# Piecewise loading of each layer's last expert pair, with its own semaphores and adjusted load counts

A Trainium2 kernel in raw Bass, reviewed for correctness before it was run.

## The reference

~~~python
import jax, jax.numpy as jnp
from jax import lax
import numpy as np
D_MODEL = 1024
BATCH = 1
SEQ = 256
DEPTH = 2
CHUNK = 64
HEAD_DIM = 64
A_HEADS = 8
A_WIDTH = A_HEADS * HEAD_DIM
A_LEFT_CHUNKS = 8
A_BAND = (A_LEFT_CHUNKS + 1) * CHUNK
REL_CLIP = 256
POOL_WINDOWS = (2, 4, 8, 16)
POOL_GROUPS = 4
POOL_GROUP_DIM = 128
B_WIDTH = POOL_GROUPS * POOL_GROUP_DIM
C_HEADS = 4
C_QK_WIDTH = C_HEADS * 2 * HEAD_DIM
C_V_DIM = 2 * HEAD_DIM
C_WIDTH = C_HEADS * C_V_DIM
Q_BLOCK = 128
ROPE_THETA = 500000.0
ROPE_DIM = HEAD_DIM // 4
N_BRANCH = 3
IN_SIZES = [A_WIDTH] * 3 + [B_WIDTH] + [C_QK_WIDTH] * 2 + [C_WIDTH] + [D_MODEL] * N_BRANCH
D_IN = sum(IN_SIZES)
N_EXPERTS = 64
TOP_K = 8
N_GROUPS = 8
TOPK_GROUPS = 4
EXPERT_DIM = 256
ROUTED_SCALE = 2.5
DISPATCH_BLOCK = 128
DN_ALPHA = (2 * DEPTH) ** 0.25
DN_BETA = (8 * DEPTH) ** -0.25
LN_EPS = 1e-5
RMS_EPS = 1e-5
kernel_name = "hybrid_chunk_causal_moe_trunk"
def layer_norm(x, g, b):
    x32 = x.astype(jnp.float32)
    mu = jnp.mean(x32, axis=-1, keepdims=True)
    var = jnp.mean(jnp.square(x32 - mu), axis=-1, keepdims=True)
    return ((x32 - mu) * lax.rsqrt(var + LN_EPS)).astype(x.dtype) * g + b
def rope_tables(seq, dtype):
    inv = ROPE_THETA ** (-jnp.arange(0, ROPE_DIM, 2, dtype=jnp.float32) / ROPE_DIM)
    ang = jnp.arange(seq, dtype=jnp.float32)[:, None] * inv[None, :]
    return jnp.cos(ang).astype(dtype), jnp.sin(ang).astype(dtype)
def apply_partial_rope(x, cos, sin):
    half = ROPE_DIM // 2
    x1, x2, rest = x[..., :half], x[..., half:ROPE_DIM], x[..., ROPE_DIM:]
    c = cos[:, None, None, :]
    s = sin[:, None, None, :]
    return jnp.concatenate([x1 * c - x2 * s, x2 * c + x1 * s, rest], axis=-1)
def chunked_relpos_attention(q, k, v, rel_bias):
    B, S = q.shape[:2]
    nc = S // CHUNK
    shp = (B, nc, CHUNK, A_HEADS, HEAD_DIM)
    qc = q.reshape(shp)
    pad = ((0, 0), (A_LEFT_CHUNKS, 0), (0, 0), (0, 0), (0, 0))
    kp = jnp.pad(k.reshape(shp), pad)
    vp = jnp.pad(v.reshape(shp), pad)
    band_shape = (B, nc, A_BAND, A_HEADS, HEAD_DIM)
    kb = jnp.stack([kp[:, j:j + nc] for j in range(A_LEFT_CHUNKS + 1)], axis=2).reshape(band_shape)
    vb = jnp.stack([vp[:, j:j + nc] for j in range(A_LEFT_CHUNKS + 1)], axis=2).reshape(band_shape)
    s = jnp.einsum('bcqhd,bckhd->bhcqk', qc, kb).astype(jnp.float32) * (HEAD_DIM ** -0.5)
    qpos = A_LEFT_CHUNKS * CHUNK + jnp.arange(CHUNK)
    kpos = jnp.arange(A_BAND)
    rel = jnp.clip(qpos[:, None] - kpos[None, :], -REL_CLIP, REL_CLIP) + REL_CLIP
    bias = rel_bias[:, rel].astype(jnp.float32)
    valid = (jnp.arange(nc)[:, None] + kpos[None, :] // CHUNK) >= A_LEFT_CHUNKS
    s = jnp.where(valid[None, None, :, None, :], s + bias[None, :, None], -jnp.inf)
    p = jax.nn.softmax(s, axis=-1).astype(v.dtype)
    o = jnp.einsum('bhcqk,bckhd->bcqhd', p, vb)
    return o.reshape(B, S, A_WIDTH)
def multiscale_pool_mixer(u, pool_w, pool_scale):
    B, S, _ = u.shape
    ug = u.reshape(B, S, POOL_GROUPS, POOL_GROUP_DIM).astype(jnp.float32)
    csp = jnp.pad(jnp.cumsum(ug, axis=1), ((0, 0), (1, 0), (0, 0), (0, 0)))
    t = jnp.arange(S)
    pooled = []
    for g, w in enumerate(POOL_WINDOWS):
        hi = csp[:, 1:, g]
        lo = jnp.pad(csp[:, :S + 1 - w, g], ((0, 0), (w - 1, 0), (0, 0)))
        cnt = jnp.minimum(t + 1, w).astype(jnp.float32)[None, :, None]
        pooled.append((hi - lo) / cnt)
    mixed = (jnp.stack(pooled, axis=2) - ug).astype(u.dtype)
    y = jnp.einsum('bsgc,gcd->bsgd', mixed, pool_w).reshape(B, S, B_WIDTH)
    return y * pool_scale
def differential_attention(q, k, v, lam, lambda_init, subln_g, cos, sin):
    B, S = q.shape[:2]
    q = apply_partial_rope(q, cos, sin) * (HEAD_DIM ** -0.5)
    k = apply_partial_rope(k, cos, sin)
    nqb = S // Q_BLOCK
    qb = jnp.moveaxis(q.reshape(B, nqb, Q_BLOCK, C_HEADS, 2, HEAD_DIM), 1, 0)
    k_chunk = jnp.arange(S) // CHUNK
    def one_block(args):
        qblk, i = args
        s = jnp.einsum('bqhcd,bkhcd->bhcqk', qblk, k).astype(jnp.float32)
        q_chunk = (i * Q_BLOCK + jnp.arange(Q_BLOCK)) // CHUNK
        mask = k_chunk[None, :] <= q_chunk[:, None]
        p = jax.nn.softmax(jnp.where(mask, s, -jnp.inf), axis=-1)
        attn = (p[:, :, 0] - lam * p[:, :, 1]).astype(v.dtype)
        return jnp.einsum('bhqk,bkhe->bqhe', attn, v)
    o = lax.map(one_block, (qb, jnp.arange(nqb)))
    o = jnp.moveaxis(o, 0, 1).reshape(B, S, C_HEADS, C_V_DIM)
    o32 = o.astype(jnp.float32)
    o = (o32 * lax.rsqrt(jnp.mean(o32 * o32, axis=-1, keepdims=True) + RMS_EPS)).astype(v.dtype) * subln_g
    return (o * (1.0 - lambda_init)).reshape(B, S, C_WIDTH)
def hybrid_mixer(x, layer_idx, w_in, rel_bias, pool_w, pool_scale, lambda_q1, lambda_k1,
                 lambda_q2, lambda_k2, subln_g, w_branch_a, w_branch_b, w_branch_c, w_out, cos, sin):
    B, S, _ = x.shape
    z = x @ w_in
    bounds = [int(v) for v in np.cumsum(IN_SIZES)[:-1]]
    qa, ka, va, ub, qc, kc, vc, ga, gb, gc = jnp.split(z, bounds, axis=-1)
    a_shape = (B, S, A_HEADS, HEAD_DIM)
    ya = chunked_relpos_attention(qa.reshape(a_shape), ka.reshape(a_shape), va.reshape(a_shape), rel_bias)
    yb = multiscale_pool_mixer(ub, pool_w, pool_scale)
    lambda_init = 0.8 - 0.6 * float(np.exp(-0.3 * layer_idx))
    lam = (jnp.exp(jnp.sum(lambda_q1.astype(jnp.float32) * lambda_k1.astype(jnp.float32)))
           - jnp.exp(jnp.sum(lambda_q2.astype(jnp.float32) * lambda_k2.astype(jnp.float32)))
           + lambda_init)
    c_shape = (B, S, C_HEADS, 2, HEAD_DIM)
    yc = differential_attention(qc.reshape(c_shape), kc.reshape(c_shape),
                                vc.reshape(B, S, C_HEADS, C_V_DIM), lam, lambda_init, subln_g, cos, sin)
    merged = (jax.nn.sigmoid(ga) * (ya @ w_branch_a)
              + jax.nn.sigmoid(gb) * (yb @ w_branch_b)
              + jax.nn.sigmoid(gc) * (yc @ w_branch_c))
    return merged @ w_out
def route(x_flat, router_w, router_bias):
    n = x_flat.shape[0]
    scores = jax.nn.sigmoid((x_flat @ router_w).astype(jnp.float32))
    choice = scores + router_bias.astype(jnp.float32)
    grp = choice.reshape(n, N_GROUPS, N_EXPERTS // N_GROUPS)
    grp_score = jnp.sum(lax.top_k(grp, 2)[0], axis=-1)
    _, top_groups = lax.top_k(grp_score, TOPK_GROUPS)
    gmask = jnp.sum(jax.nn.one_hot(top_groups, N_GROUPS), axis=1) > 0
    emask = jnp.repeat(gmask, N_EXPERTS // N_GROUPS, axis=1)
    _, idx = lax.top_k(jnp.where(emask, choice, -jnp.inf), TOP_K)
    w = jnp.take_along_axis(scores, idx, axis=-1)
    w = w / jnp.sum(w, axis=-1, keepdims=True) * ROUTED_SCALE
    return idx, w.astype(x_flat.dtype)
def routed_experts(x_flat, idx, wts, w_gate_up, w_down):
    n, d = x_flat.shape
    nk = n * TOP_K
    e = idx.reshape(nk)
    tok = jnp.arange(nk, dtype=jnp.int32) // TOP_K
    gate = wts.reshape(nk)
    order = jnp.argsort(e)
    e_s, tok_s, gate_s = e[order], tok[order], gate[order]
    counts = jnp.zeros((N_EXPERTS,), jnp.int32).at[e].add(1)
    padded = (counts + DISPATCH_BLOCK - 1) // DISPATCH_BLOCK * DISPATCH_BLOCK
    start = jnp.cumsum(counts) - counts
    pend = jnp.cumsum(padded)
    pstart = pend - padded
    dest = pstart[e_s] + (jnp.arange(nk, dtype=jnp.int32) - start[e_s])
    nb = (nk + DISPATCH_BLOCK - 1) // DISPATCH_BLOCK + N_EXPERTS
    rows = nb * DISPATCH_BLOCK
    row_tok = jnp.full((rows,), n, jnp.int32).at[dest].set(tok_s)
    row_gate = jnp.zeros((rows,), gate.dtype).at[dest].set(gate_s)
    blk_expert = jnp.minimum(
        jnp.searchsorted(pend, jnp.arange(nb, dtype=jnp.int32) * DISPATCH_BLOCK, side='right'),
        N_EXPERTS - 1)
    x_pad = jnp.concatenate([x_flat, jnp.zeros((1, d), x_flat.dtype)], axis=0)
    def one_block(args):
        t, g, ex = args
        h = x_pad[t] @ w_gate_up[ex]
        h = jax.nn.silu(h[:, :EXPERT_DIM]) * h[:, EXPERT_DIM:]
        return (h @ w_down[ex]) * g[:, None]
    y = lax.map(one_block, (row_tok.reshape(nb, DISPATCH_BLOCK),
                            row_gate.reshape(nb, DISPATCH_BLOCK), blk_expert))
    out = jnp.zeros((n + 1, d), y.dtype).at[row_tok].add(y.reshape(rows, d))
    return out[:n]
def shared_expert(x_flat, w_gate_up, w_down):
    h = x_flat @ w_gate_up
    return (jax.nn.silu(h[:, :EXPERT_DIM]) * h[:, EXPERT_DIM:]) @ w_down
def setup_inputs(seed: int = 0) -> dict:
    key = jax.random.key(seed)
    ks = jax.random.split(key, 24)
    L, D, E, F = DEPTH, D_MODEL, N_EXPERTS, EXPERT_DIM
    def nrm(k, shape, scale):
        return jax.random.normal(k, shape, jnp.float32) * scale
    return {
        "x": nrm(ks[0], (BATCH, SEQ, D), 1.0),
        "w_in": nrm(ks[1], (L, D, D_IN), D ** -0.5),
        "rel_bias": nrm(ks[2], (L, A_HEADS, 2 * REL_CLIP + 1), 0.2),
        "pool_w": nrm(ks[3], (L, POOL_GROUPS, POOL_GROUP_DIM, POOL_GROUP_DIM), POOL_GROUP_DIM ** -0.5),
        "pool_scale": 1.0 + nrm(ks[4], (L, B_WIDTH), 0.05),
        "lambda_q1": nrm(ks[5], (L, HEAD_DIM), 0.1),
        "lambda_k1": nrm(ks[6], (L, HEAD_DIM), 0.1),
        "lambda_q2": nrm(ks[7], (L, HEAD_DIM), 0.1),
        "lambda_k2": nrm(ks[8], (L, HEAD_DIM), 0.1),
        "subln_g": 1.0 + nrm(ks[9], (L, C_V_DIM), 0.05),
        "w_branch_a": nrm(ks[10], (L, A_WIDTH, D), A_WIDTH ** -0.5),
        "w_branch_b": nrm(ks[11], (L, B_WIDTH, D), B_WIDTH ** -0.5),
        "w_branch_c": nrm(ks[12], (L, C_WIDTH, D), C_WIDTH ** -0.5),
        "w_out": nrm(ks[13], (L, D, D), D ** -0.5 * DN_BETA),
        "ln1_g": 1.0 + nrm(ks[14], (L, D), 0.05),
        "ln1_b": nrm(ks[15], (L, D), 0.02),
        "router_w": nrm(ks[16], (L, D, E), D ** -0.5),
        "router_bias": nrm(ks[17], (L, E), 0.01),
        "expert_w_gate_up": nrm(ks[18], (L, E, D, 2 * F), D ** -0.5),
        "expert_w_down": nrm(ks[19], (L, E, F, D), F ** -0.5 * DN_BETA),
        "shared_w_gate_up": nrm(ks[20], (L, D, 2 * F), D ** -0.5),
        "shared_w_down": nrm(ks[21], (L, F, D), F ** -0.5 * DN_BETA),
        "ln2_g": 1.0 + nrm(ks[22], (L, D), 0.05),
        "ln2_b": nrm(ks[23], (L, D), 0.02),
    }
def reference(x, w_in, rel_bias, pool_w, pool_scale, lambda_q1, lambda_k1, lambda_q2, lambda_k2,
              subln_g, w_branch_a, w_branch_b, w_branch_c, w_out, ln1_g, ln1_b, router_w, router_bias,
              expert_w_gate_up, expert_w_down, shared_w_gate_up, shared_w_down, ln2_g, ln2_b):
    B, S, D = x.shape
    cos, sin = rope_tables(S, x.dtype)
    for l in range(DEPTH):
        h = hybrid_mixer(x, l, w_in[l], rel_bias[l], pool_w[l], pool_scale[l],
                         lambda_q1[l], lambda_k1[l], lambda_q2[l], lambda_k2[l], subln_g[l],
                         w_branch_a[l], w_branch_b[l], w_branch_c[l], w_out[l], cos, sin)
        x = layer_norm(DN_ALPHA * x + h, ln1_g[l], ln1_b[l])
        xf = x.reshape(B * S, D)
        idx, wts = route(xf, router_w[l], router_bias[l])
        y = (routed_experts(xf, idx, wts, expert_w_gate_up[l], expert_w_down[l])
             + shared_expert(xf, shared_w_gate_up[l], shared_w_down[l]))
        x = layer_norm(DN_ALPHA * x + y.reshape(B, S, D), ln2_g[l], ln2_b[l])
    return x
_drawn_inputs = setup_inputs
def setup_inputs(seed=0):
    import zlib
    import numpy as np
    out = dict(_drawn_inputs(seed))
    spreads = {}
    factors = {}
    for name, (base, spread) in spreads.items():
        noise = np.random.default_rng([zlib.crc32(name.encode()), seed]).standard_normal(out[name].shape)
        drawn = base * np.exp(spread * noise) if base else spread * noise
        out[name] = __import__('jax').numpy.asarray(drawn.astype(out[name].dtype))
    for name, factor in factors.items():
        out[name] = (out[name] * factor).astype(out[name].dtype)
    return out
~~~

## The kernel before

This version passed the check below.

Parts that the change does not touch are left out, as marked.

~~~python
from collections import namedtuple
from contextlib import ExitStack
import concourse.bass as bass
from concourse import mybir
F32 = mybir.dt.float32
F32R = mybir.dt.float32r
BF16 = mybir.dt.bfloat16
I32 = mybir.dt.int32
ALU = mybir.AluOpType
ACT = mybir.ActivationFunctionType
AX = mybir.AxisListType.X
P = 128
D = 1024
KD = D // P
S = 256
TT = S // P
L = 2
CHUNK = 64
WIDTH = 512
KW = WIDTH // P
NE = 64
PAIRS = NE // 2
FE = 256
KF = FE // P
SLOTS = 64
HALF = SLOTS // TT
WIDE = 3
WIDE_GROUPS = 8
ROUNDS = P // HALF
GROUPS = 8
TOPK_GROUPS = 4
ROUTED_SCALE = 2.5
ALPHA = (2 * L) ** 0.25
LN_EPS = 1e-5
RMS_EPS = 1e-5
REL_CLIP = 256
NEG = -1e30
POOL_WINDOWS = (2, 4, 8, 16)
ROPE_THETA = 500000.0
ROPE_DIM = 16
ROPE_ROWS = CHUNK + ROPE_DIM
CONST = {}
CONST_COLS = 0
for _name, _width in (("ident", P), ("cos", S), ("sin", S), ("mask", S), ("iota", HALF),
                      ("earlier", GROUPS * GROUPS), ("ones", P), ("ramp", 4 * 16), ("rounds", ROUNDS - 1), ("token", 1), ("tokens", P), ("before", P)):
    CONST[_name] = (CONST_COLS, CONST_COLS + _width)
    CONST_COLS += _width
Z_BLOCKS = [("va", 1024), ("qa", 0), ("ka", 512), ("qc", 2048), ("kc", 2560), ("vc", 3072), ("ub", 1536),
            ("ga", 3584), ("ga", 4096), ("gb", 4608), ("gb", 5120), ("gc", 5632), ("gc", 6144)]
BLOCKS = ([("z", b) for b in range(9)] + [("branch", 0)] + [("z", 9), ("z", 10), ("branch", 1)]
          + [("z", 11), ("z", 12), ("branch", 2), ("out", 0), ("out", 1), ("shared_up", 0), ("shared_down", 0)])
NB = len(BLOCKS)
WBUFS = 3
UNITS = 8
FIRST_UP = 14
def unit(i):
    return i // 4, (i % 4) // 2, i % 2
def plan():
    sc = lambda i: [("scores", i, 0), ("scores", i, 1)]
    tr = lambda i: [("turn", i, j) for j in range(2 if unit(i)[0] == 0 else 1)]
    after = {
        6: sc(0) + sc(1), 8: tr(0) + tr(1) + sc(2) + sc(3),
        10: [("pv", 0, 0), ("pv", 1, 0)] + tr(2) + tr(3),
        12: [("pv", 2, 0), ("pv", 3, 0)] + sc(4) + sc(5), 14: tr(4) + tr(5) + sc(6) + sc(7),
        16: [("pv", 4, 0), ("pv", 5, 0)] + tr(6) + tr(7),
        17: [("pv", 6, 0), ("pv", 7, 0)] + [("branch", 0, j) for j in range(4)], 18: [("pool", 0, 0), ("pool", 1, 0)],
        19: [("rms", 0, 0), ("rms", 1, 0)],
        21: [("branch", 1, j) for j in range(4)], 25: [("branch", 2, j) for j in range(4)],
    }
    tasks = [("xt", 0, g) for g in range(4)]
    for u in range(2 * len(Z_BLOCKS)):
# ... lines 72 to 74 left out
PLAN = plan()
NT = len(PLAN)
INDEX = {task: n for n, task in enumerate(PLAN)}
RING = 8
FIRST_WIDE, LAST_WIDE = INDEX["z", 2, 0], INDEX["branch", 2, 0]
# ... lines 80 to 93 left out
BANK_AT = rotation()
WIDE_LAST = [[t for t in PLAN[:LAST_WIDE] if BANK_AT[0, t][0] == b][-1] for b in range(4, RING)]
CHUNKS = []
# ... lines 97 to 99 left out
NC = len(CHUNKS)
CHUNK_AT = {c: n for n, c in enumerate(CHUNKS)}
LAST_TASK = [("z", 2 * b + h, 0) if kind == "z" else ("branch", b, 2 * h + 1) for kind, b, h in CHUNKS if kind != "out"]
AFTER_TASK = {task: n + WBUFS for n, task in enumerate(LAST_TASK) if n + WBUFS < NC}
def low_tasks():
    at = {}
    for task, n in AFTER_TASK.items():
        first = INDEX[task]
        last = first
        while last + 1 < NT and PLAN[last + 1][0] not in ("z", "branch", "xt"):
            last += 1
        inside = [PLAN[k] for k in range(first, last + 1) if PLAN[k][0] == "scores" and PLAN[k][2] == 1]
        long = [PLAN[k] for k in range(first, last + 1) if PLAN[k] == ("rms", 0, 0)]
        at[inside[0] if inside else long[0] if long else PLAN[last]] = n
    return at
LOW_AT = low_tasks()
assert len(LOW_AT) == len(AFTER_TASK)
BLOCK_OF_Z = {b: n for n, (kind, b) in enumerate(BLOCKS) if kind == "z"}
BLOCK_OF = {(kind, b): n for n, (kind, b) in enumerate(BLOCKS) if kind != "z"}
Group = namedtuple("Group", "m base width half")
def gathers(width):
    return [(k,) for k in range(KD)] if width == WIDE else [(2 * q, 2 * q + 1) for q in range(KD // 2)]
def gathers_in(step, width, following):
    if following is None:
        return (), ()
    if following.width == WIDE:
        return (((0, 1), (2,)), ((3, 4), (5,)), ((6,), (7,)))[step]
    if width == WIDE:
        return (((0,), (1,)), ((2,), ()), ((3,), ()))[step]
    return (((0,), (1,)), ((2,), (3,)))[step]
def build(nc, x, w_in, rel_bias, pool_w, pool_scale, lambda_q1, lambda_k1, lambda_q2, lambda_k2, subln_g,
          w_branch_a, w_branch_b, w_branch_c, w_out, ln1_g, ln1_b, router_w, router_bias,
          expert_w_gate_up, expert_w_down, shared_w_gate_up, shared_w_down, ln2_g, ln2_b, consts, lambda_init,
          out):
    with ExitStack() as ctx:
        def sb(name, shape, dt=F32):
            return ctx.enter_context(nc.sbuf_tensor(name, shape, dt))
        def sem(name):
            return ctx.enter_context(nc.semaphore(name))
# ... lines 139 to 142 left out
        subln_sb = sb("subln_sb", [P, L])
        router_sb = sb("router_sb", [P, KD, NE])
        rbias_sb = sb("rbias_sb", [P, L, NE])
        before_b = sb("before_b", [P, P], BF16)
        ones_b = sb("ones_b", [P, P], BF16)
# ... lines 148 to 173 left out
        def region(name, size):
            first = (nc.sbuf_base + 31) // 32 * 32
            sb(name, [P, size // 4])
            return lambda n, offset, shape, dt=F32: nc.alloc_sbuf_tensor_at(n, shape, dt, offset=first + offset)
        KB = 1024
        place = region("weights_region", 48 * KB)
        gu_c = place("gu_c", 0, [P, 2, KD, 2 * FE])
        dn_a = place("dn_a", 32 * KB, [P, 2, KF, D])
        w_hi = [place(f"w_hi{n}", 16 * n * KB, [P, KD, S], F32R) for n in range(WBUFS)]
        w_lo = [place(f"w_lo{n}", (16 * n + 8) * KB, [P, KD, S], F32R) for n in range(WBUFS)]
# ... lines 184 to 189 left out
        ring_w = place("ring_w", 0, [P, 2, 4096])
        dn_c = place("dn_c", 0, [P, 2, KF, D])
        xe_odd = place("xe_odd", 16 * KB, [P, KD, 2 * WIDE * SLOTS])
        x_t = place("x_t", 24 * KB, [P, KD, S])
# ... lines 194 to 198 left out
        y_lo = place("y_lo", 12 * KB, [P, D], F32R)
        score = place("score", 12 * KB, [P, TT, NE])
        choice = place("choice", 12 * KB + 512, [P, TT, NE])
        replaced = place("replaced", 13 * KB, [P, TT, NE])
        sel = place("sel", 13 * KB + 512, [P, TT, NE])
        top = place("top", 14 * KB, [P, TT * GROUPS, 8])
        beats = place("beats", 14 * KB + 512, [P, TT, GROUPS, GROUPS])
        ties = place("ties", 15 * KB, [P, TT, GROUPS, GROUPS])
        sh_silu = sb("sh_silu", [P, KF, S])[:]
        sh_t = sb("sh_t", [P, KF, S])[:]
        arena_at = (nc.sbuf_base + 31) // 32 * 32
        arena = sb("arena", [P, 20480])
# ... lines 211 to 223 left out
        gu_b = view(0, 2, KD, 2 * FE)
        dn_b = view(8192, 2, KF, D)
        gu_a = view(12288, 2, KD, 2 * FE)
        xe_t = [xe_even[:], xe_odd[:]]
        gu = [gu_a, gu_b, gu_c[:]]
        dn = [dn_a[:], dn_b, dn_c[:]]
        qa_t, ka_t, va = view(0, KW, S), view(1024, KW, S), view(2048, TT, WIDTH)
        qc_t, kc_t, vc = view(3072, KW, S), view(4096, KW, S), view(5120, TT, WIDTH)
# ... lines 232 to 247 left out
        banks = [ctx.enter_context(nc.psum_tensor(f"bank{n}", [P, 512], F32)) for n in range(8)]
# ... lines 249 to 251 left out
        PICKED = 480
        bank_picks = banks[4][:, PICKED:PICKED + 2 * WIDE]
        def const(name):
            a, b = CONST[name]
            return cst[:, a:b]
        ident = const("ident")
        x_in = [sem(f"x_in{t}") for t in range(TT)]
        const_in = sem("const_in")
        first_in = [sem(f"first_in{c}") for c in range(2)]
        small_in = sem("small_in")
        params_in = sem("params_in")
        bias_in = sem("bias_in")
        ln_in = sem("ln_in")
        block_in = [sem("block_in0"), sem("block_in1")]
        gu_in = [sem(f"gu_in{n}") for n in range(3)]
        dn_in = [sem(f"dn_in{n}") for n in range(3)]
        out_done = sem("out_done")
        bank_ready = sem("bank_ready")
        bank_free = [sem(f"bank_free{n}") for n in range(RING)]
        setup_done = sem("setup_done")
        x_hi_ready = sem("x_hi_ready")
        y_hi_ready_of = [sem(f"y{n}_hi_ready") for n in "abc"]
        y_lo_ready_of = [sem(f"y{n}_lo_ready") for n in "abc"]
        w_hi_ready = sem("w_hi_ready")
        first_high_ready = sem("first_high_ready")
        first_low_ready = sem("first_low_ready")
        w_lo_ready = sem("w_lo_ready")
        lam_ready = sem("lam_ready")
        lam_exp = sem("lam_exp")
        bias_masked = sem("bias_masked")
        max_ready = sem("max_ready")
        exp_ready = sem("exp_ready")
# ... lines 284 to 316 left out
        xe_ready = sem("xe_ready")
        up_done = sem("up_done")
        silu_ready = sem("silu_ready")
        hid_clear = sem("hid_clear")
# ... lines 321 to 325 left out
        onehot_t_ready = sem("onehot_t_ready")
        y_done = sem("y_done")
        y_hi_ready = sem("y_hi_ready")
        y_ready = sem("y_ready")
        combined = sem("combined")
        acc_done = sem("acc_done")
        dve_step = sem("dve_step")
        loads_cleared = sem("loads_cleared")
        def at(l, task):
            return (l * NT + INDEX[task], *BANK_AT[l, task])
# ... lines 336 to 344 left out
        def more_rounds(eng, l):
            eng.wait_ge(count_ready, l + 1)
            more = eng.value_load(count_i[0:1, l:l + 1], min_val=0, max_val=ROUNDS - 1)
            return eng.snap(more).with_bounds(min_val=0, max_val=ROUNDS - 1)
        def x_tile(t, j):
            return t[:, 4 * (j % 2):4 * (j % 2) + 4, P * (j // 2):P * (j // 2) + P]
# ... lines 351 to 358 left out
            if kind == "out":
                return ring_w[:, BLOCK_OF[kind, b] % 2, :].rearrange("p (k n) -> p k n", k=KD)[:, KW * h:KW * h + KW, :]
            return ring_w[:, BLOCK_OF[kind, b] % 2, :].rearrange("p (k n) -> p k n", k=KW)[:, :, WIDTH * h:WIDTH * h + WIDTH]
        def chunk_part(buffers, n):
            part = buffers[n % WBUFS][:]
            return part if CHUNKS[n][0] == "z" else part.rearrange("p (k a) n -> p k (a n)", k=KW)
        HALVES = PAIRS // 2
        SHORT_FROM = WIDE * WIDE_GROUPS + 2
        IN_LONG = SHORT_FROM // 3 + 1
        assert SHORT_FROM % 3 == 2 and SHORT_FROM % 2 == 0 and SHORT_FROM < PAIRS
        def short_steps(more):
            return more * HALVES + (HALVES - SHORT_FROM // 2)
        def short_loops(more):
            return more * (HALVES // 2) + (HALVES - SHORT_FROM // 2 - 1) // 2
        def loads_before(l, shorts, slot):
            return l * (IN_LONG - 1) if slot == 2 else l * IN_LONG + shorts
        def triple(start, l, g):
            return Group(start - 4 * l + g, 4 * start + 16 * l + KD * g, WIDE, g % 2)
        def double(start, l, t, half):
            return Group(start - 4 * l + WIDE_GROUPS + t, 4 * start + 16 * l + KD * WIDE_GROUPS + KD // 2 * t, 2, half)
        def norm_std(act, l, which, t):
            act.wait_ge(var_ready, TT * (2 * l + which) + t + 1)
            nc.scalar.activation(std[:, t:t + 1], mean_var[:, t, 1:2], ACT.Sqrt,
                                 bias=eps[:, 0:1]).then_inc(std_ready, 1)
        def load_ln(eng, l, which):
            g, b = ((ln1_g, ln1_b), (ln2_g, ln2_b))[which]
            eng.dma_start(ln_gb[which][:, 0, :], g[l].partition_broadcast(P)).then_inc(ln_in, 16)
            eng.dma_start(ln_gb[which][:, 1, :], b[l].partition_broadcast(P)).then_inc(ln_in, 16)
        def load_bias(eng, l):
            head = 2 * REL_CLIP + 1
            rows = bass.AP(tensor=rel_bias.tensor, offset=rel_bias.offset + l * 8 * head + REL_CLIP - P + 1,
# ... lines 390 to 396 left out
        def _(sp):
# ... lines 398 to 402 left out
            def load_block(l, n):
                kind, b = BLOCKS[n]
                slot, before = n % 2, n - 2
                bl = l if before >= 0 else l - 1
                before %= NB
# ... lines 408 to 414 left out
                if kind == "z":
                    c = Z_BLOCKS[b][1]
                    dst = ring_w[:, slot, :].rearrange("p (k n) -> p k n", k=KD)
                    src = w_in[l, :, c:c + WIDTH].rearrange("(k p) n -> p k n", p=P)
                    if (l, n) == (0, 0):
                        for c, ks in enumerate((slice(0, KW), slice(KW, KD))):
                            sp.dma_start(dst[:, ks, 0:S], src[:, ks, 0:S]).then_inc(first_in[c], 16)
                        dst, src = dst[:, :, S:], src[:, :, S:]
                elif kind == "branch":
                    dst = ring_w[:, slot, :].rearrange("p (k n) -> p k n", k=KW)
                    src = (w_branch_a, w_branch_b, w_branch_c)[b][l].rearrange("(k p) n -> p k n", p=P)
                elif kind == "out":
                    dst = ring_w[:, slot, :].rearrange("p (k n) -> p k n", k=KD)
                    src = w_out[l, :, 512 * b:512 * b + 512].rearrange("(k p) n -> p k n", p=P)
                elif kind == "shared_up":
                    dst = ring_w[:, slot, :]
                    src = shared_w_gate_up[l].rearrange("(p k) n -> p (k n)", k=KD)
                else:
                    dst = ring_w[:, slot, 0:KF * D].rearrange("p (k n) -> p k n", k=KF)
                    src = shared_w_down[l].rearrange("(k p) n -> p k n", p=P)
                sp.dma_start(dst, src).then_inc(block_in[slot], 16)
            def load_up(l, slot, pair):
                sp.dma_start(gu[slot], expert_w_gate_up[l, bass.ds(2 * pair, 2)]
                             .rearrange("e (p k) n -> p e k n", k=KD)).then_inc(gu_in[slot], 16)
            def load_down(l, slot, pair):
                sp.dma_start(dn[slot], expert_w_down[l, bass.ds(2 * pair, 2)]
                             .rearrange("e (p k) n -> p e k n", k=KF)).then_inc(dn_in[slot], 16)
            def load_after(l, slot, pair, used):
                sp.wait_ge(up_done, used)
                sp.sem_inc(loads_cleared, 1)
                load_up(l, slot, pair)
                sp.wait_ge(y_done, 2 * used)
                sp.sem_inc(loads_cleared, 1)
                load_down(l, slot, pair)
            def load_consts():
                sp.dma_start(cst[:, P:], consts[:, P:CONST["before"][0]]).then_inc(const_in, 16)
                sp.dma_start(before_in, consts[:, CONST["before"][0]:]).then_inc(const_in, 16)
            def load_smalls():
                for l in range(L):
                    for n, vec in enumerate((lambda_q1, lambda_k1, lambda_q2, lambda_k2)):
                        sp.dma_start(lam_in[:, l, n, :], vec[l].partition_broadcast(P)).then_inc(small_in, 16)
                    sp.dma_start(rbias_sb[:, l, :], router_bias[l].partition_broadcast(P)).then_inc(small_in, 16)
                    with nc.allow_non_contiguous_dma(reason="a few hundred words, once"):
                        sp.dma_start(pool_s_sb[:, l], pool_scale[l].rearrange("(g p) -> p g", p=P)).then_inc(small_in, 16)
                        sp.dma_start(subln_sb[:, l:l + 1], subln_g[l].rearrange("(p a) -> p a", a=1)).then_inc(small_in, 16)
            def swap_halves(l, i):
                src = (qc_t, kc_t)[i]
                for h in range(2):
                    wait_evac(sp, l, ("z", (6, 8)[i] + h, 0))
                if i:
# ... lines 465 to 470 left out
            for l in range(L):
# ... lines 472 to 494 left out
                load_block(l, NB - 1)
                sp.wait_ge(h_ready, 2 * TT * (l + 1))
                load_down(l, 0, 0)
                load_up(l, 2, 2)
                sp.wait_ge(shared_up_done, 2 * (l + 1))
                load_down(l, 2, 2)
                more = more_rounds(sp, l)
                with sp.Fori(0, SHORT_FROM // 3 - 1) as i:
                    for u in range(3):
                        load_after(l, u, 3 * i + 3 + u, 2 * start + 3 * i + u + 1)
                for n in range(SHORT_FROM - 2, SHORT_FROM):
                    load_after(l, n % 3, n, 2 * start + n - 2)
                if l + 1 < L:
                    sp.wait_ge(y_done, 2 * (2 * start + SHORT_FROM - 2))
                    load_block(l + 1, 0)
                with sp.Fori(0, short_steps(more)) as i:
                    pair = 2 * ((i + SHORT_FROM // 2) & (HALVES - 1))
                    for u in range(2):
                        load_after(l, u, pair + u, 2 * (i + start) + SHORT_FROM + u - 1)
                if l + 1 < L:
                    sp.wait_ge(acc_done, 2 * TT * (l + 1))
                    load_block(l + 1, 1)
                start = start + more * HALVES + HALVES
            for t in range(TT):
                for h in range(2):
                    cols = slice(512 * h, 512 * h + 512)
                    sp.wait_ge(normed, 2 * TT * (L - 1) + 2 * t + h + 1)
                    for c in range(TT):
                        sp.dma_start(out[0, P * c + CHUNK * t:P * c + CHUNK * t + CHUNK, cols],
                                     x_tok[CHUNK * c:CHUNK * c + CHUNK, t, cols]).then_inc(out_done, 16)
            sp.wait_ge(out_done, 16 * 2 * TT * TT)
        @block.gpsimd
        def _(pool):
            for l in range(L):
                pool.wait_ge(bias_in, 16 * (l + 1))
                pool.memset(bias_rev[0:CHUNK, :, 0:CHUNK], NEG).then_inc(bias_masked, 1)
                for task in PLAN:
# ... lines 532 to 536 left out
                    W = P * (qt + 1)
# ... lines 538 to 548 left out
        def _(act):
            def split_high(l, n):
                kind, b, h = CHUNKS[n]
                block = BLOCK_OF_Z[b] if kind == "z" else BLOCK_OF[kind, b]
                if (l, n) == (0, 0):
                    for c in range(2):
                        ks = slice(KW * c, KW * c + KW)
                        act.wait_ge(first_in[c], 16)
                        nc.scalar.copy(chunk_part(w_hi, n)[:, ks, :], chunk_in(n)[:, ks, :]
                                       ).then_inc((first_high_ready, w_hi_ready)[c], 1)
                    return
# ... lines 560 to 568 left out
            for l in range(L):
# ... lines 570 to 667 left out
                def gather_out(g, q):
# ... lines 669 to 671 left out
                    nc.scalar.copy(xe_t[g.half][:, ks[0]:ks[-1] + 1, 0:cols],
                                   bank_gather[q % 2][:, 0:len(ks) * cols].rearrange("p (c n) -> p c n", c=len(ks))
                                   ).then_inc(xe_ready, 1)
                def pair_step(n, g, odd, step, following=None, last=False):
                    bank_up, bank_other = (bank_even, bank_odd)[::-1 if odd else 1]
                    act.wait_ge(up_done, n + 1)
                    nc.scalar.activation(hid[:], bank_up[:, 0:FE], ACT.Silu).then_inc(silu_ready, 1)
                    if last and not odd and l + 1 < L:
# ... lines 680 to 687 left out
                    for h in range(2):
                        act.wait_ge(y_done, 2 * n + h + 1)
                        nc.scalar.activation(y_hi[:, 512 * h:512 * h + 512], (bank_other, bank_up)[h][:], ACT.Identity,
                                             scale=slot_info[:, step, 0:1]).then_inc(y_hi_ready, 1)
# ... lines 692 to 728 left out
        def _(dve):
# ... lines 730 to 737 left out
            def setup():
# ... lines 739 to 744 left out
                v.memset(eps[:, 0:1], LN_EPS).then_inc(setup_done, 1)
                v.memset(slot_of[:, :, ROUNDS * NE:], -float(S)).then_inc(setup_done, 1)
                v.memset(eps[:, 1:2], RMS_EPS).then_inc(setup_done, 1)
                dve.wait_ge(setup_done, 6)
# ... lines 749 to 928 left out
            def later_rounds(l):
# ... lines 930 to 933 left out
                settle()
                v.tensor_scalar(count_i[:, l:l + 1], count_f[:], 0.0, None, ALU.add).then_inc(count_ready, 1)
                for r in range(1, ROUNDS):
                    step(v.tensor_scalar(slot_of[:, :, r * NE:(r + 1) * NE], slot_of[:, :, 0:NE], float(-HALF * r), None,
# ... lines 938 to 948 left out
            for l in range(L):
                for task in PLAN:
# ... lines 951 to 972 left out
                    elif kind == "scores":
                        branch, qt, g = unit(i)
                        W = P * (qt + 1)
# ... lines 976 to 1091 left out
                def picked(g, behind, col, gate_col, width):
# ... lines 1093 to 1098 left out
                    gates(gate_col, width)
                def pair_step(n, g, odd, step, combined_before, last=False):
                    bank_up, bank_other = (bank_even, bank_odd)[::-1 if odd else 1]
                    dve.wait_ge(gate_s_ready, g.m + 1)
                    dve.wait_ge(silu_ready, n + 1)
                    v.tensor_tensor(hid[:], hid[:], bank_up[:, FE:2 * FE], ALU.mult).then_inc(hid_ready, 1)
                    dve.wait_ge(hid_turned, n + 1)
                    v.tensor_copy(hid_t[:], bank_up[:, 0:FE].rearrange("p (k n) -> p k n", k=KF)).then_inc(hid_t_ready, 1)
                    if combined_before is not None:
                        dve.wait_ge(combined, combined_before)
                    v.tensor_scalar(onehot_t[:], const("tokens"), slot_info[:, step, 1:2], None, ALU.is_equal).then_inc(onehot_t_ready, 1)
                    for h in range(2):
                        if last and h == 1:
# ... lines 1112 to 1162 left out
        def _(pe):
# ... lines 1164 to 1221 left out
            for l in range(L):
                for task in PLAN:
# ... lines 1224 to 1283 left out
                    elif kind == "scores":
                        branch, qt, g = unit(i)
                        W = P * (qt + 1)
# ... lines 1287 to 1303 left out
                    elif kind == "pv":
# ... lines 1305 to 1307 left out
                        if i in (0, 4):
                            first = 0 if branch == 0 else 10
                            wait_evac(pe, l, ("z", first, 0))
                            wait_evac(pe, l, ("z", first + 1, 0))
                        for m in range(4 if branch == 0 else 2):
                            for kt in range(qt + 1):
# ... lines 1314 to 1332 left out
                    elif kind == "branch":
# ... lines 1334 to 1342 left out
                        for c in range(2):
                            cols = slice(P * (2 * (j % 2) + c), P * (2 * (j % 2) + c) + P)
                            for k in range(KW):
                                for a, w in ((0, 0), (0, 1), (1, 0)):
                                    ins = mm(b[:, S * c:S * c + S], w_parts[a][:, k, cols],
                                             (y_hi_of, y_lo_of)[w][i][:, k, :], start=(k == 0 and a + w == 0),
                                             stop=(k == KW - 1 and a == 1))
                    elif kind == "router":
                        ins = route_tile(l, 1)
                    elif kind == "rank":
                        pe.wait_ge(sel_ready, l + 1)
                        if l == 0:
                            pe.wait_ge(setup_done, 6)
                        mm(b[:, 0:NE], before_b[:], sel_b[:, 0, :], start=True, stop=True)
                        mm(b[:, NE:2 * NE], before_b[:], sel_b[:, 1, :], start=True, stop=True)
                        mm(b[:, 2 * NE:3 * NE], ones_b[:], sel_b[:, 0, :], start=True, stop=True)
                        ins = mm(b[:, 3 * NE:4 * NE], ones_b[:], sel_b[:, 1, :], start=True, stop=True)
                    ins.then_inc(bank_ready, 1)
                    if l and task == ("xt", 0, 0):
# ... lines 1362 to 1385 left out
                def gather(g, q):
                    if q == 0:
                        pe.wait_ge(s_ready, g.m + 1 + l)
                    if q >= 2:
                        pe.wait_ge(xe_ready, g.base + q - 1)
                    cols = 2 * g.width * SLOTS
                    for c, k in enumerate(gathers(g.width)[q]):
                        slots_of = bank_gather[q % 2][:, cols * c:cols * c + cols].rearrange("p (e t s) -> p e t s", t=TT, s=HALF)
                        for t in range(TT):
                            picked = onehot[:, t, 0:cols // TT].rearrange("p (e s) -> p e s", s=HALF)
                            for part in (xg_hi, xg_lo):
                                ins = mm(slots_of[:, :, t, :], part[:, t, k, :], picked, start=(t == 0 and part is xg_hi),
# ... lines 1398 to 1410 left out
                def down_shared(t, h):
                    n = BLOCK_OF["shared_down", 0]
                    pe.wait_ge(sh_ready, 2 * l + t + 1)
                    for k in range(KF):
                        ins = mm(acc[t][h][:], sh_t[:, k, P * t:P * t + P],
                                 ring_w[:, n % 2, D * k + 512 * h:D * k + 512 * h + 512],
                                 start=(k == 0), stop=(k == KF - 1))
                    return ins
                def scatter(t, half, part):
                    rows = slice(SLOTS * t, SLOTS * t + SLOTS)
                    return mm(acc[t][half][:], onehot_t[rows, :], part[rows, 512 * half:512 * half + 512],
                              start=False, stop=True, skip_group_check=True)
                def combine(half):
                    for part in (y_hi, y_lo):
                        for t in range(TT):
                            ins = scatter(t, half, part)
                    return ins
                def pair_step(n, g, odd, step, slot, loads, following=None, first=False):
                    bank_up, bank_other = (bank_even, bank_odd)[::-1 if odd else 1]
                    early, late = gathers_in(step, g.width, following)
                    pe.wait_ge(gu_in[slot], 16 * loads)
                    if not first:
                        pe.wait_ge(y_ready, 2 * n - 1)
                    for k in range(KD):
                        if step == 0:
                            per = KD // len(gathers(g.width))
                            if k % per == 0:
                                pe.wait_ge(xe_ready, g.base + k // per + 1)
                        for e in range(2):
                            c = SLOTS * (2 * step + e)
                            ins = mm(bank_up[SLOTS * e:SLOTS * e + SLOTS, :], xe_t[g.half][:, k, c:c + SLOTS],
                                     gu[slot][:, e, k, :], start=(k == 0), stop=(k == KD - 1))
                    ins.then_inc(up_done, 1)
                    for q in early:
                        gather(following, q)
                    if not first:
                        pe.wait_ge(y_ready, 2 * n)
                        pe.wait_ge(onehot_t_ready, n)
                        combine(0)
                        for q in late:
                            gather(following, q)
                    pe.wait_ge(hid_ready, n + 1)
                    for k in range(KF):
                        ins = nc.tensor.transpose(bank_up[:, P * k:P * k + P], hid[:, k::KF], ident)
                    ins.then_inc(hid_turned, 1)
                    if first:
                        for q in late:
                            gather(following, q)
                    else:
                        combine(1).then_inc(combined, 1)
                    pe.wait_ge(hid_t_ready, n + 1)
                    pe.wait_ge(dn_in[slot], 16 * loads)
                    for h in range(2):
                        for k in range(KF):
                            for q in range(2 * TT):
                                c = SLOTS * (q % 2) + HALF * (q // 2)
                                ins = mm((bank_other, bank_up)[h][HALF * q:HALF * q + HALF, :], hid_t[:, k, c:c + HALF],
                                         dn[slot][:, q % 2, k, 512 * h:512 * h + 512], start=(k == 0), stop=(k == KF - 1))
                        ins.then_inc(y_done, 1)
                by_bank = {at(l, task)[1]: task for task in PLAN}
                pe.wait_ge(xg_hi_ready, TT * (l + 1))
                pe.wait_ge(xg_lo_ready, TT * (l + 1))
                for b in (0, 3):
                    wait_evac(pe, l, by_bank[b])
                block_ready(l, BLOCK_OF["shared_down", 0])
                for q in range(4):
                    ins = down_shared(q // 2, q % 2)
                    gather(triple(start, l, 0), 2 * q)
                    gather(triple(start, l, 0), 2 * q + 1)
# ... lines 1480 to 1482 left out
                for n in range(WIDE * WIDE_GROUPS):
                    g, step = divmod(n, WIDE)
                    following = triple(start, l, g + 1) if g + 1 < WIDE_GROUPS else double(start, l, 0, 0)
                    pair_step(2 * start + n, triple(start, l, g), n % 2, step, n % 3, loads_before(l, shorts, n % 3) + n // 3 + 1,
                              following, first=n == 0)
                for u in range(2):
                    n = WIDE * WIDE_GROUPS + u
                    pair_step(2 * start + n, double(start, l, 0, 0), u, u, n % 3, loads_before(l, shorts, n % 3) + n // 3 + 1,
                              double(start, l, 1, 1))
                more = more_rounds(pe, l)
                with pe.Fori(0, short_loops(more)) as i:
                    for u in range(4):
                        t = 2 * i + 1 + u // 2
                        pair_step(2 * start + 4 * i + SHORT_FROM + u, double(start, l, t, (1 + u // 2) % 2), u % 2, u % 2, u % 2,
                                  loads_before(l, shorts, u % 2) + 2 * i + u // 2 + IN_LONG + 1,
                                  double(start, l, t + 1, u // 2))
                shorts = shorts + short_steps(more)
                start = start + more * HALVES + HALVES
                for u in range(2):
                    pair_step(2 * start - 2 + u, double(start - HALVES, l, 3, 1), u, u, u, loads_before(l + 1, shorts, u))
                pe.wait_ge(onehot_t_ready, 2 * start)
                pe.wait_ge(y_ready, 4 * start - 1)
                for half in range(2):
                    for part, ready in ((y_hi, y_hi_ready), (y_lo, y_ready)):
                        if half:
                            pe.wait_ge(ready, 4 * start)
                        for t in range(TT):
                            ins = scatter(t, half, part)
                            if part is y_lo:
                                ins.then_inc(acc_done, 1)
def _constants():
    import numpy as np
    c = np.zeros((P, CONST_COLS), np.float32)
    def put(name, value):
        a, b = CONST[name]
# ... lines 1518 to 1520 left out
    inv = np.float32(ROPE_THETA) ** (-np.arange(0, ROPE_DIM, 2, dtype=np.float32) / np.float32(ROPE_DIM))
    ang = np.arange(S, dtype=np.float32)[:, None] * inv[None, :].astype(np.float32)
    cos, sin = np.ones((P, S), np.float32), np.zeros((P, S), np.float32)
    for base in (0, CHUNK):
# ... lines 1525 to 1533 left out
    put("mask", mask)
    put("iota", np.arange(HALF)[None, :])
    put("rounds", HALF * np.arange(1.0, ROUNDS)[None, :])
    g = np.arange(GROUPS)
    put("earlier", (g[None, :] < g[:, None]).astype(np.float32).reshape(1, -1))
    put("before", (p[:, None] < p[None, :]).astype(np.float32))
    put("ones", 1.0)
    put("token", 1.0 + p[:, None])
    put("tokens", 1.0 + np.arange(P)[None, :])
    t = np.arange(16)
    put("ramp", np.concatenate([w / np.minimum(t + 1, w) for w in POOL_WINDOWS]).astype(np.float32)[None, :])
    return c
_INS = ["x", "w_in", "rel_bias", "pool_w", "pool_scale", "lambda_q1", "lambda_k1", "lambda_q2", "lambda_k2",
        "subln_g", "w_branch_a", "w_branch_b", "w_branch_c", "w_out", "ln1_g", "ln1_b", "router_w", "router_bias",
        "expert_w_gate_up", "expert_w_down", "shared_w_gate_up", "shared_w_down", "ln2_g", "ln2_b"]
def kernel(**inputs):
    import numpy as _np
    import concourse.bacc as _bacc
    from concourse import mybir as _mybir
    from concourse.bass_utils import run_bass_kernel_spmd as _run
    nc = _bacc.Bacc("TRN2", target_bir_lowering=False, num_devices=1, dynamic_dma_scratch_size=1024)
    arrays, args = {}, []
    for name in _INS:
        a = _np.ascontiguousarray(inputs[name])
        arrays[f"in_{name}"] = a
        args.append(nc.dram_tensor(f"in_{name}", a.shape, _mybir.dt.from_np(a.dtype), kind="ExternalInput").ap())
    table = _constants()
    arrays["in_consts"] = table
    args.append(nc.dram_tensor("in_consts", table.shape, _mybir.dt.from_np(table.dtype), kind="ExternalInput").ap())
    args.append([0.8 - 0.6 * float(_np.exp(-0.3 * l)) for l in range(L)])
    args.append(nc.dram_tensor("out_0", (1, S, D), _mybir.dt.float32, kind="ExternalOutput").ap())
# ... lines 1565 to 1568 left out
~~~

## The change

The final expert pair of each layer has no later work to hide its weight load behind, so the change cuts that load into pieces. The gate/up weights arrive as four DMAs over `k` and the down weights as four DMAs over output half and expert. The tensor engine can then start on the first pieces while the rest are still on the way. Two new semaphores, `last_up_in` and `last_down_in`, count the pieces, and the slot-1 counts in `loads_before` are reduced by one load per layer to match.

~~~diff
--- before.py
+++ after.py
@@ -52,8 +52,9 @@
 NB = len(BLOCKS)
 WBUFS = 3
 UNITS = 8
 FIRST_UP = 14
+LAST_UP = 4
 def unit(i):
     return i // 4, (i % 4) // 2, i % 2
 def plan():
     sc = lambda i: [("scores", i, 0), ("scores", i, 1)]
@@ -264,8 +265,10 @@
         ln_in = sem("ln_in")
         block_in = [sem("block_in0"), sem("block_in1")]
         gu_in = [sem(f"gu_in{n}") for n in range(3)]
         dn_in = [sem(f"dn_in{n}") for n in range(3)]
+        last_up_in = sem("last_up_in")
+        last_down_in = sem("last_down_in")
         out_done = sem("out_done")
         bank_ready = sem("bank_ready")
         bank_free = [sem(f"bank_free{n}") for n in range(RING)]
         setup_done = sem("setup_done")
@@ -370,9 +373,9 @@
             return more * HALVES + (HALVES - SHORT_FROM // 2)
         def short_loops(more):
             return more * (HALVES // 2) + (HALVES - SHORT_FROM // 2 - 1) // 2
         def loads_before(l, shorts, slot):
-            return l * (IN_LONG - 1) if slot == 2 else l * IN_LONG + shorts
+            return l * (IN_LONG - 1) if slot == 2 else l * (IN_LONG - slot) + shorts
         def triple(start, l, g):
             return Group(start - 4 * l + g, 4 * start + 16 * l + KD * g, WIDE, g % 2)
         def double(start, l, t, half):
             return Group(start - 4 * l + WIDE_GROUPS + t, 4 * start + 16 * l + KD * WIDE_GROUPS + KD // 2 * t, 2, half)
@@ -445,8 +448,22 @@
                 load_up(l, slot, pair)
                 sp.wait_ge(y_done, 2 * used)
                 sp.sem_inc(loads_cleared, 1)
                 load_down(l, slot, pair)
+            def load_last(l, used):
+                weights = expert_w_gate_up[l, NE - 2:NE].rearrange("e (p k) n -> p e k n", k=KD)
+                sp.wait_ge(up_done, used)
+                sp.sem_inc(loads_cleared, 1)
+                for c in range(LAST_UP):
+                    ks = slice(KD // LAST_UP * c, KD // LAST_UP * (c + 1))
+                    sp.dma_start(gu[1][:, :, ks], weights[:, :, ks]).then_inc(last_up_in, 16)
+                weights = expert_w_down[l, NE - 2:NE].rearrange("e (p k) n -> p e k n", k=KF)
+                sp.wait_ge(y_done, 2 * used)
+                sp.sem_inc(loads_cleared, 1)
+                for h in range(2):
+                    cols = slice(512 * h, 512 * h + 512)
+                    for e in range(2):
+                        sp.dma_start(dn[1][:, e, :, cols], weights[:, e, :, cols]).then_inc(last_down_in, 16)
             def load_consts():
                 sp.dma_start(cst[:, P:], consts[:, P:CONST["before"][0]]).then_inc(const_in, 16)
                 sp.dma_start(before_in, consts[:, CONST["before"][0]:]).then_inc(const_in, 16)
             def load_smalls():
@@ -506,12 +523,15 @@
                     load_after(l, n % 3, n, 2 * start + n - 2)
                 if l + 1 < L:
                     sp.wait_ge(y_done, 2 * (2 * start + SHORT_FROM - 2))
                     load_block(l + 1, 0)
-                with sp.Fori(0, short_steps(more)) as i:
+                with sp.Fori(0, short_steps(more) - 1) as i:
                     pair = 2 * ((i + SHORT_FROM // 2) & (HALVES - 1))
                     for u in range(2):
                         load_after(l, u, pair + u, 2 * (i + start) + SHORT_FROM + u - 1)
+                last = 2 * (start + more * HALVES + HALVES) - 1
+                load_after(l, 0, PAIRS - 2, last - 2)
+                load_last(l, last - 1)
                 if l + 1 < L:
                     sp.wait_ge(acc_done, 2 * TT * (l + 1))
                     load_block(l + 1, 1)
                 start = start + more * HALVES + HALVES
@@ -1424,15 +1444,18 @@
                     for part in (y_hi, y_lo):
                         for t in range(TT):
                             ins = scatter(t, half, part)
                     return ins
-                def pair_step(n, g, odd, step, slot, loads, following=None, first=False):
+                def pair_step(n, g, odd, step, slot, loads, following=None, first=False, last=False):
                     bank_up, bank_other = (bank_even, bank_odd)[::-1 if odd else 1]
                     early, late = gathers_in(step, g.width, following)
-                    pe.wait_ge(gu_in[slot], 16 * loads)
+                    if not last:
+                        pe.wait_ge(gu_in[slot], 16 * loads)
                     if not first:
                         pe.wait_ge(y_ready, 2 * n - 1)
                     for k in range(KD):
+                        if last and k % (KD // LAST_UP) == 0:
+                            pe.wait_ge(last_up_in, 16 * (LAST_UP * l + k // (KD // LAST_UP) + 1))
                         if step == 0:
                             per = KD // len(gathers(g.width))
                             if k % per == 0:
                                 pe.wait_ge(xe_ready, g.base + k // per + 1)
@@ -1458,10 +1481,13 @@
                             gather(following, q)
                     else:
                         combine(1).then_inc(combined, 1)
                     pe.wait_ge(hid_t_ready, n + 1)
-                    pe.wait_ge(dn_in[slot], 16 * loads)
+                    if not last:
+                        pe.wait_ge(dn_in[slot], 16 * loads)
                     for h in range(2):
+                        if last:
+                            pe.wait_ge(last_down_in, 32 * (2 * l + h + 1))
                         for k in range(KF):
                             for q in range(2 * TT):
                                 c = SLOTS * (q % 2) + HALF * (q // 2)
                                 ins = mm((bank_other, bank_up)[h][HALF * q:HALF * q + HALF, :], hid_t[:, k, c:c + HALF],
@@ -1498,9 +1524,9 @@
                                   double(start, l, t + 1, u // 2))
                 shorts = shorts + short_steps(more)
                 start = start + more * HALVES + HALVES
                 for u in range(2):
-                    pair_step(2 * start - 2 + u, double(start - HALVES, l, 3, 1), u, u, u, loads_before(l + 1, shorts, u))
+                    pair_step(2 * start - 2 + u, double(start - HALVES, l, 3, 1), u, u, u, loads_before(l + 1, shorts, u), last=u == 1)
                 pe.wait_ge(onehot_t_ready, 2 * start)
                 pe.wait_ge(y_ready, 4 * start - 1)
                 for half in range(2):
                     for part, ready in ((y_hi, y_hi_ready), (y_lo, y_ready)):
~~~

## The check

The check is the build for the chip, then a run in the instruction-level simulator with its race detector on. The run must end, and the outputs must be finite and agree with the reference within bounds. The ways it can end:

A. it passes
B. a data race: two accesses to the same memory (SBUF, PSUM or DRAM) that nothing orders, a PSUM bank conflict among them
C. a semaphore race: a wait that different increments can meet, or an increment or clear that is not ordered with a wait and can change what the wait sees
D. deadlock or hang: instructions wait on each other for ever, whether the build finds the cycle, the simulator stops, or the run times out
E. NaN or inf turns up in an output or on the way
F. wrong values: finite, but they differ from the reference by more than the check allows
G. a read of memory that was never written or still holds another tile's data, or an access out of bounds
H. the build refuses the kernel: no space, an operand or instruction that the hardware rules do not allow, or a check of the builder such as low-precision accumulation
I. the chip stops the program with an error

## The review, before the run

**Constants.** `HALVES` = 16, `SHORT_FROM` = 26, `IN_LONG` = 9. `short_steps(more)` = 16·more + 3 and `short_loops(more)` = 8·more + 1.

**Loop trips on SP.** The short loop now runs 16·more + 2 trips, at least 2. The trip taken out had `i` = 16·more + 2, so `pair` = 2·((i + 13) & 15) = 30. The new code loads pair 30 with `load_after(l, 0, PAIRS - 2, last - 2)` and experts 62 and 63 in `load_last`. The pairs are right.

**Reuse of slots.** `last` = 2·start + 32·more + 31. The old removed trip waited for `used` = 2·start + 32·more + 29 and + 30. These equal `last - 2` and `last - 1`. Both `up_done` and `y_done` therefore still cover the previous user of `gu[1]` and `dn[1]`. Safe.

**Slot counts.** Slot 1 gets 9 + short_steps − 1 ordinary loads per layer. `l * (IN_LONG - slot) + shorts` gives 8·l + shorts, which is correct. Slot 0 keeps 9·l + shorts and slot 2 keeps 8·l. The short-loop waits add `2 * i + u // 2 + IN_LONG + 1`, still correct. The last step skips `gu_in[1]` and `dn_in[1]`, which `load_last` does not increment. No missing count, so no hang.

**Shapes.** `gu[1][:, :, ks]` and `weights[:, :, ks]` are both [128, 2, 2, 512]. `dn[1][:, e, :, cols]` and its source are both [128, 2, 512]. The four pieces cover each buffer once, without overlap. Dtypes and the order of matmuls are unchanged, so the numerics are too.

**Totals of the new semaphores.** Per layer `last_up_in` gains 64 and its waits are 64·l + 16, 32, 48, 64. `last_down_in` gains 64 and its waits are 64·l + 32, 64. The totals agree. The final wait in each layer means everything has landed, so later reuse of the arena is ordered through PE as before.

**Intermediate waits: least trust.** SP issues four DMAs back to back, each `.then_inc(last_up_in, 16)`, with no wait between them. PE then does `pe.wait_ge(last_up_in, 16 * (LAST_UP * l + k // (KD // LAST_UP) + 1))`.

In layer 0 the first wait is for 16 while up to 64 can be on the way. Nothing ties that 16 to piece 0. The Trainium skill's "DMA: Bandwidth & Descriptors" says a DMA's increments come from up to 16 engines that finish independently. It says completion is not FIFO per issuing engine, and that two DMAs in flight on one semaphore can fill each other's count.

For example, ten completions of piece 0 and six of piece 1 give 16, while six engines of piece 0 have not landed. PE would then read `gu[1][:, e, 0, :]` too early. The waits for 32 and 48 have the same weakness; only 64 is sound.

`last_down_in` repeats it. The h = 0 wait for 32 is meant to cover the two first-half DMAs, but the two second-half DMAs on the same semaphore can contribute.

The visible older code avoids this pattern. The two early chunks have `first_in[c]`, the x tiles have `x_in[t]`, and the expert slots have one semaphore each. In `load_after`, a new load into a slot starts only after `up_done` or `y_done` proves the previous one was consumed. `out_done` shares a semaphore but is waited on for its full total.

A detector that treats completions on one queue as unordered will report the wait itself. If it instead takes one queue as ordered, the version passes. If it only checks memory, the same defect shows as a data race on `gu_b`. In a plain simulated run the values would probably still be right.

**Rest.** Two more semaphores are unlikely to exceed the 256 on the core, of which some are reserved. `loads_cleared` keeps its count of two per load. No PSUM bank use changes.

A 0.29, B 0.06, C 0.58, D 0.02, E 0.01, F 0.01, G 0.01, H 0.02, I 0.00

Forecast: C

## The result

The version failed with a semaphore race.

~~~text
SemaphoreRace: PE (I-9389) waits for semaphore $117 last_up_in >= 16, which can be met by SP (I-355) (incremented it to 16) and also by SP (I-358) (incremented it to 64): on hardware the wait may pass after either.
~~~

## The repair

A later version passed the same check. Against the failing version:

~~~diff
--- before.py
+++ after.py
@@ -260,20 +260,20 @@
         const_in = sem("const_in")
         first_in = [sem(f"first_in{c}") for c in range(2)]
         small_in = sem("small_in")
         params_in = sem("params_in")
         bias_in = sem("bias_in")
         ln_in = sem("ln_in")
         block_in = [sem("block_in0"), sem("block_in1")]
         gu_in = [sem(f"gu_in{n}") for n in range(3)]
         dn_in = [sem(f"dn_in{n}") for n in range(3)]
-        last_up_in = sem("last_up_in")
-        last_down_in = sem("last_down_in")
+        last_up_in = [sem(f"last_up_in{c}") for c in range(LAST_UP)]
+        last_down_in = [sem(f"last_down_in{h}") for h in range(2)]
         out_done = sem("out_done")
         bank_ready = sem("bank_ready")
         bank_free = [sem(f"bank_free{n}") for n in range(RING)]
         setup_done = sem("setup_done")
         x_hi_ready = sem("x_hi_ready")
         y_hi_ready_of = [sem(f"y{n}_hi_ready") for n in "abc"]
         y_lo_ready_of = [sem(f"y{n}_lo_ready") for n in "abc"]
         w_hi_ready = sem("w_hi_ready")
         first_high_ready = sem("first_high_ready")
@@ -449,26 +449,26 @@
                 sp.wait_ge(y_done, 2 * used)
                 sp.sem_inc(loads_cleared, 1)
                 load_down(l, slot, pair)
             def load_last(l, used):
                 weights = expert_w_gate_up[l, NE - 2:NE].rearrange("e (p k) n -> p e k n", k=KD)
                 sp.wait_ge(up_done, used)
                 sp.sem_inc(loads_cleared, 1)
                 for c in range(LAST_UP):
                     ks = slice(KD // LAST_UP * c, KD // LAST_UP * (c + 1))
-                    sp.dma_start(gu[1][:, :, ks], weights[:, :, ks]).then_inc(last_up_in, 16)
+                    sp.dma_start(gu[1][:, :, ks], weights[:, :, ks]).then_inc(last_up_in[c], 16)
                 weights = expert_w_down[l, NE - 2:NE].rearrange("e (p k) n -> p e k n", k=KF)
                 sp.wait_ge(y_done, 2 * used)
                 sp.sem_inc(loads_cleared, 1)
                 for h in range(2):
                     cols = slice(512 * h, 512 * h + 512)
                     for e in range(2):
-                        sp.dma_start(dn[1][:, e, :, cols], weights[:, e, :, cols]).then_inc(last_down_in, 16)
+                        sp.dma_start(dn[1][:, e, :, cols], weights[:, e, :, cols]).then_inc(last_down_in[h], 16)
             def load_consts():
                 sp.dma_start(cst[:, P:], consts[:, P:CONST["before"][0]]).then_inc(const_in, 16)
                 sp.dma_start(before_in, consts[:, CONST["before"][0]:]).then_inc(const_in, 16)
             def load_smalls():
                 for l in range(L):
                     for n, vec in enumerate((lambda_q1, lambda_k1, lambda_q2, lambda_k2)):
                         sp.dma_start(lam_in[:, l, n, :], vec[l].partition_broadcast(P)).then_inc(small_in, 16)
                     sp.dma_start(rbias_sb[:, l, :], router_bias[l].partition_broadcast(P)).then_inc(small_in, 16)
                     with nc.allow_non_contiguous_dma(reason="a few hundred words, once"):
@@ -1448,19 +1448,19 @@
                 def pair_step(n, g, odd, step, slot, loads, following=None, first=False, last=False):
                     bank_up, bank_other = (bank_even, bank_odd)[::-1 if odd else 1]
                     early, late = gathers_in(step, g.width, following)
                     if not last:
                         pe.wait_ge(gu_in[slot], 16 * loads)
                     if not first:
                         pe.wait_ge(y_ready, 2 * n - 1)
                     for k in range(KD):
                         if last and k % (KD // LAST_UP) == 0:
-                            pe.wait_ge(last_up_in, 16 * (LAST_UP * l + k // (KD // LAST_UP) + 1))
+                            pe.wait_ge(last_up_in[k // (KD // LAST_UP)], 16 * (l + 1))
                         if step == 0:
                             per = KD // len(gathers(g.width))
                             if k % per == 0:
                                 pe.wait_ge(xe_ready, g.base + k // per + 1)
                         for e in range(2):
                             c = SLOTS * (2 * step + e)
                             ins = mm(bank_up[SLOTS * e:SLOTS * e + SLOTS, :], xe_t[g.half][:, k, c:c + SLOTS],
                                      gu[slot][:, e, k, :], start=(k == 0), stop=(k == KD - 1))
                     ins.then_inc(up_done, 1)
@@ -1480,19 +1480,19 @@
                         for q in late:
                             gather(following, q)
                     else:
                         combine(1).then_inc(combined, 1)
                     pe.wait_ge(hid_t_ready, n + 1)
                     if not last:
                         pe.wait_ge(dn_in[slot], 16 * loads)
                     for h in range(2):
                         if last:
-                            pe.wait_ge(last_down_in, 32 * (2 * l + h + 1))
+                            pe.wait_ge(last_down_in[h], 32 * (l + 1))
                         for k in range(KF):
                             for q in range(2 * TT):
                                 c = SLOTS * (q % 2) + HALF * (q // 2)
                                 ins = mm((bank_other, bank_up)[h][HALF * q:HALF * q + HALF, :], hid_t[:, k, c:c + HALF],
                                          dn[slot][:, q % 2, k, 512 * h:512 * h + 512], start=(k == 0), stop=(k == KF - 1))
                         ins.then_inc(y_done, 1)
                 by_bank = {at(l, task)[1]: task for task in PLAN}
                 pe.wait_ge(xg_hi_ready, TT * (l + 1))
                 pe.wait_ge(xg_lo_ready, TT * (l + 1))
~~~

## Why

**The fault.** `load_last` issues the four gate/up pieces in a loop with no wait between them, and all four count on one semaphore:

`sp.dma_start(gu[1][:, :, ks], weights[:, :, ks]).then_inc(last_up_in, 16)`

The tensor engine wants the pieces one at a time and waits on partial totals of that semaphore:

`pe.wait_ge(last_up_in, 16 * (LAST_UP * l + k // (KD // LAST_UP) + 1))`

With `l` = 0 and `k` = 0 the threshold is 16·(4·0 + 0 + 1) = 16. This is the only wait for 16, because layer 1 starts at 80. It is meant to say that piece 0 has landed.

Up to four DMAs, worth 64, can be in flight when PE reaches it, and nothing orders them across the 16 engines. Any mixture of increments adding up to 16 lets PE through.

**The message.** It names exactly this wait: `last_up_in >= 16`. I-355 raised the semaphore to 16 and I-358 raised it to 64. At 16 per DMA, those are the first and the fourth increment of layer 0. In the simulated run the count rose in steps, but SP issues the fourth DMA without waiting for the first's completion or for PE to pass its wait. Either can therefore be the one that satisfies it.

The waits for 32 and 48 have the same weakness. The wait for 64 is sound, since it needs all four pieces. In layer 1 the pattern repeats with 80, 96 and 112 unsound and 128 sound.

`last_down_in` has the same form. Four DMAs share it, and the `h` = 0 wait of layer 0 asks for 32 of 64. The message does not mention it.

**The repair.** `last_up_in` becomes one semaphore per piece. Piece `c` increments `last_up_in[c]`, and PE waits for `16 * (l + 1)` on that same member. Only one DMA per layer touches it.

The layer-1 DMA for a piece is issued only after `sp.wait_ge(up_done, used)`. That proves PE has long passed the layer-0 waits. So exactly one DMA can supply each threshold.

`last_down_in` becomes one semaphore per output half. Two DMAs, `e` = 0 and 1, still share each member. The wait is for their full sum, `32 * (l + 1)`, so both must have landed and their order does not matter.

This is a cure and does not merely silence the check: each wait now implies that the bytes PE is about to read have arrived. The piecewise start is kept.

**Lines with no part in it.** The shortened SP loop, `loads_before`, the thresholds `last - 2` and `last - 1`, the slices and the `last` flag in `pair_step` are the same in the version that passed.

**Not settled.** The message gives one wait. Whether the later `last_up_in` waits and the `last_down_in` wait would have been reported with only the first one fixed is not run. Nor is it shown why the message pairs I-355 with the fourth DMA and not the second. Whether the failing version's outputs would have been right is not shown either.

## On a chip

It could do harm on a chip: PE could pass the wait with part of piece 0 still on the way and multiply with weights left in `gu[1]` by the pair that used that slot before, giving wrong values with no error. This rests on the Trainium skill's "DMA: Bandwidth & Descriptors", which says that DMAs from one issuing engine need not complete in order and that two in flight on one semaphore can fill each other's count, with stale data observed that way on trn2. No chip run of this kernel is shown.

## The review in hindsight

The review named the fault, the line and the letter. The deciding step was to compare the first threshold with what could be in flight: "In layer 0 the first wait is for 16 while up to 64 can be on the way. Nothing ties that 16 to piece 0." The tool's message reports that same wait.

It also separated the sound waits from the unsound ones, noting "only 64 is sound". It set `out_done` apart because that shared semaphore is waited on for its full total. The repair follows the same line: the two down DMAs of a half still share a semaphore, waited on for the full 32.

The bookkeeping it closed, such as loop trips, slot counts and reuse thresholds, is unchanged in the version that passed.

The main doubt it kept was whether the detector would treat one queue as ordered, and its 0.29 for A fits that. For the hardware, the skill page it cited already answers this. Only the checker's model was open, and the message shows the checker agrees with the page.

## What to carry to other kernels

When one load is split into pieces so that a consumer can start early, give each piece that is waited on separately its own semaphore. DMAs in flight together may share one only if the wait is for their full sum. For every DMA wait, add up all the increments that can be in flight together before it passes: if the sum exceeds what the threshold still needs, the wait does not prove that a particular piece has landed. Issuing the DMAs in order from one engine does not order their completions.
